# A change to a kernel

A Trainium2 kernel in raw Bass. Each change is traced through the code before it is run; then its result is given, and at the end why.

## The inputs

From the reference program:

~~~python
D_MODEL = 1024
BATCH = 1
SEQ = 512
DEPTH = 2
CHUNK = 64
N_META = 16
N_A_LAYERS = DEPTH // 2
N_B_LAYERS = DEPTH - N_A_LAYERS
D_RNN = 3 * D_MODEL // 2
N_LRU_BLOCKS = 16
LRU_BLOCK = D_RNN // N_LRU_BLOCKS
LRU_C = 8.0
CONV_A_WIDTH = 4
N_FOX_HEADS = 16
FOX_HEAD_DIM = D_MODEL // N_FOX_HEADS
Q_BLOCK = 128
D_FF = ((8 * D_MODEL // 3 + 255) // 256) * 256
CONV_F_WIDTH = 3
DN_ALPHA = (2 * DEPTH) ** 0.25
DN_BETA = (8 * DEPTH) ** -0.25
LN_EPS = 1e-5
SSD_D_INNER = D_MODEL
SSD_HEADDIM = 64
SSD_HEADS = SSD_D_INNER // SSD_HEADDIM
SSD_GROUPS = 2
SSD_STATE = 128
SSD_CONV = 5
SSD_CHUNK = 128
MLSTM_D = D_MODEL
MLSTM_HEADS = 8
MLSTM_HEADDIM = MLSTM_D // MLSTM_HEADS
MLSTM_CHUNK = 128
GLA_HEADS = 4
GLA_DK = D_MODEL // 2
GLA_DV = D_MODEL
GLA_HEAD_DK = GLA_DK // GLA_HEADS
GLA_HEAD_DV = GLA_DV // GLA_HEADS
GLA_RANK = 16
GLA_TAU = 16.0
GLA_CHUNK = 64
FFN_DIM = 11 * D_MODEL // 4
FFN_CONV = 3
NORM_EPS = 1e-6
SSD_XBC = SSD_D_INNER + 2 * SSD_GROUPS * SSD_STATE
def setup_inputs(seed=0):
    out = dict(first_inputs(seed))
    for name, value in second_inputs(seed + 1).items():
        if name != "x":
            out[name + "_2"] = value
    return out
def setup_inputs(seed=0):
    import zlib
    import numpy as np
    out = dict(_drawn_inputs(seed))
    spreads = {}
    factors = {'a_b_r': 25.186, 'a_b_i': 8.0, 'ab_ig_bias_2': 8.0}
    for name, (base, spread) in spreads.items():
        noise = np.random.default_rng([zlib.crc32(name.encode()), seed]).standard_normal(out[name].shape)
        drawn = base * np.exp(spread * noise) if base else spread * noise
        out[name] = jnp.asarray(drawn.astype(out[name].dtype))
    for name, factor in factors.items():
        out[name] = (out[name] * factor).astype(out[name].dtype)
    return out
~~~

## The kernel

This version passes the check below. Parts that the changes do not touch are left out, as marked.

~~~python
from contextlib import ExitStack
import concourse.bass as bass
from concourse import mybir
import numpy as np
F32 = mybir.dt.float32
ALU = mybir.AluOpType
ACT = mybir.ActivationFunctionType
AXX = mybir.AxisListType.X
ds = bass.ds
P = 128
D = 1024
KD = D // P
META = 16
SEQ = 512
T1 = META + SEQ
T2 = SEQ
# ... lines 17 to 20 left out
NF = DFF // P
SLOTS = 4
BUFS = 4
# ... lines 24 to 26 left out
UNITS = {}
# ... lines 28 to 33 left out
N_UNITS = _u
COLS = {}
# ... lines 36 to 66 left out
    def loop(self, i, per, begin=0):
        self.n -= begin * per
        self.start, self.per, self.begin = self.n, per, begin
        self.at = i * per
    def end(self, trips):
        assert self.n - self.start == self.per, ("per", self.n - self.start)
        self.n += (trips - 1 + self.begin) * self.per
        self.at = 0
def build(nc, x_t, units, cols, gate_w2, out):
    ctx = ExitStack()
    with ctx:
# ... lines 78 to 81 left out
        X = sb("residual", [P, KD, T1])
        Z = sb("stream", [P, KD, T1])
        A = sb("acts", [P, NF, T1])
        W = sb("w_ring", [P, SLOTS, KD, P])
        PAR = sb("params", [P, N_COLS])
        ID = sb("identity", [P, P])
        ONES = sb("ones", [P, P])
        MEANW = sb("mean_weights", [P, 3, P])
# ... lines 90 to 94 left out
        SMALL = sb("small", [P, 192])
        SCR = sb("scratch", [P, 20200])
        PS = ctx.enter_context(nc.psum_tensor("psum", [P, 8, 512], F32))
        PSF = PS[:, :, :].rearrange("p b c -> p (b c)")
        SQ_AT = 0
        def scratch(at, *shape):
            n = int(np.prod(shape))
            v = SCR[:, at:at + n]
            if len(shape) == 2:
                v = v.rearrange("p (a b) -> p a b", a=shape[0])
            if len(shape) == 3:
                v = v.rearrange("p (a b c) -> p a b c", a=shape[0], b=shape[1])
            return v
        def ps_tile(bank, T, rows=P):
# ... lines 109 to 113 left out
        def col(name, k=0, rows=P):
            if isinstance(k, int):
                return PAR[0:rows, COLS[name] + k:COLS[name] + k + 1]
            return PAR[0:rows, ds(k + COLS[name], 1)]
# ... lines 118 to 120 left out
        tile_free = sem("tile_free")
# ... lines 122 to 133 left out
        def S(name):
            if name not in sems:
                sems[name] = sem(name)
            return sems[name]
# ... lines 138 to 166 left out
        def product_done(i, b, p, q, before=0):
# ... lines 168 to 170 left out
        def copy_done(i, b, n, q, before=0):
            return i * 8 + (8 * (b + 1 - before) + 2 * (n - 1) + q + 1)
        def add_done(i, b, what, q, before=0):
# ... lines 174 to 198 left out
        TILES = {}
# ... lines 200 to 226 left out
                def tile(j):
                    buffer_free("fox", i, 4, j, 4)
                    s = unit(UNITS["fox"], i, 4, j)
                    if j == 2:
                        chunks = [(1, 0, 0, META)] + [(0, P * q, META + P * q, P) for q in range(4)]
                        gemm_tokens(bank(j), s, h, chunks).then_inc(tile_full, 1)
                    else:
                        gemm(bank(j), [(s, 0, KD)], h, T1).then_inc(tile_full, 1)
# ... lines 235 to 297 left out
        def fox_act(act, c, full):
# ... lines 299 to 306 left out
            with act.Fori(0, KD) as i:
# ... lines 308 to 321 left out
                def scaled(n):
# ... lines 323 to 327 left out
                    nc.scalar.activation(fx_o[0:qn, 64 * hh:64 * hh + 64], PS[0:qn, 2, 64 * hh:64 * hh + 64], ACT.Copy,
                                         scale=fx_rs[0:qn, n % 4:n % 4 + 1]).then_inc(S("fx_on"), 1)
                for n, (ch, hh) in enumerate(STEPS):
# ... lines 331 to 336 left out
                    nc.scalar.activation(fx_p[0:qn, n % 2, 0:ke], PSF[0:qn, base:base + ke], ACT.Exp, bias=fx_nm[0:qn, n % 2:n % 2 + 1],
                                         accum_out=fx_sum[0:qn, n % 2:n % 2 + 1]).then_inc(S("fx_exp"), 1)
# ... lines 339 to 396 left out
        NC4 = T2 // P
# ... lines 398 to 422 left out
        def quarters(ap):
            return ap.rearrange("p (j c) -> p j c", j=NC4)
# ... lines 425 to 434 left out
        def ssd_pe(pe, unit, buffer_free, gemm, gemm_tokens, h):
# ... lines 436 to 447 left out
            def tile(name, t):
                buffer_free(name, 0, 0, t, 2)
                s = unit(UNITS[name], 0, 0, t)
                gemm((TILES[name] + t) % 2, [(s, 0, KD)], h, T2).then_inc(tile_full, 1)
# ... lines 452 to 465 left out
            for d, upto in ((0, LOWER), (1, UPPER)):
                half = slice(32 * d, 32 * d + 32)
# ... lines 468 to 473 left out
            for d, rest in ((0, AFTER), (1, PRIOR)):
                half = slice(32 * d, 32 * d + 32)
# ... lines 476 to 556 left out
            def within(hd):
# ... lines 558 to 573 left out
                half = slice(64 * hh, 64 * hh + 64)
# ... lines 575 to 595 left out
        def ssd_act(act, c, full):
# ... lines 597 to 605 left out
            def silu(q):
                act.wait_ge(S("sd_conv"), q + 1)
                if q < 4:
                    dst = sd_b[:, q, :] if q < 2 else sd_c[:, q - 2, :]
# ... lines 610 to 654 left out
            for hd in range(16):
# ... lines 656 to 658 left out
                for d in range(2):
                    for j in range(NC4):
                        at = T2 * d + P * j
                        fall = a.activation(sd_e[:, hd % 2, at:at + P], PS[:, 2 + 2 * (hd % 2) + d, P * j:P * j + P], ACT.Relu,
                                            bias=mx_cs[:, j, 32 * d + hd:32 * d + hd + 1], scale=-1.0)
# ... lines 664 to 678 left out
        def conv_rest(dve, c, b, w0, signal):
            w = lambda k: PAR[:, w0 + k:w0 + k + 1]
            for k in range(1, 5):
                ins = nc.vector.scalar_tensor_tensor(out=sd_y[:, b, :], in0=sd_xp[:, b, k:k + T2], scalar=w(k), in1=sd_y[:, b, :],
# ... lines 683 to 686 left out
        def ssd_dve(dve, c, log1p_of_exp):
# ... lines 688 to 702 left out
            for d in range(2):
                cols_ = slice(32 * d, 32 * d + 16)
                ins = v.scalar_tensor_tensor(out=la[:, :, cols_], in0=dt_cols[:, :, cols_], scalar=-1.0, in1=over(mx_nega[:, 16 * d:16 * d + 16], 16),
                                             op0=ALU.mult, op1=ALU.mult)
            ins.then_inc(S("mx_la"), 1)
            for q in range(12):
                dve.wait_ge(S("sd_tap"), q + 1)
                conv_rest(dve, c, q % 2, COLS["ab_conv"] + 6 * (8 + q if q < 4 else q - 4), "sd_conv")
                if q == 4:
# ... lines 712 to 714 left out
                    for d in range(2):
                        ins = v.tensor_tensor(g_cols[:, :, 32 * d:32 * d + 8], x[:, :, 32 * d + 24:32 * d + 32], mx_cs[:, :, 32 * d + 16:32 * d + 24],
                                              ALU.subtract)
                    ins.then_inc(S("mx_g"), 1)
                if q == 6:
                    for g in range(2):
                        dve.wait_ge(S("sd_cbp"), g + 1)
                        for d, keep in ((0, LOWER), (1, UPPER)):
                            v.tensor_tensor(quarters(sd_cbm[:, g, d, :]), quarters(PS[:, 2 + g, :]), over(keep[:, :], P), ALU.mult).then_inc(S("sd_cbm"), 1)
# ... lines 724 to 730 left out
            for d in range(2):
                own = slice(32 * d, 32 * d + 8)
                ins = v.tensor_tensor(fl_cols[:, :, own], quarters(PS[:, 5, 0:256])[:, :, own], mx_cs[:, :, 32 * d + 16:32 * d + 24], ALU.add)
            ins.then_inc(S("mx_fm"), 1)
# ... lines 735 to 742 left out
            def state(n):
# ... lines 744 to 754 left out
                v.tensor_tensor(now, now, psum, ALU.add).then_inc(S("sd_h"), 1)
# ... lines 756 to 769 left out
            def with_dt(p):
# ... lines 771 to 775 left out
                for d in range(2):
                    at = 32 * d + 2 * p
                    ins = v.tensor_tensor(four(sd_xdt[p % 2][:, d, :, :]), four(sd_xt[:, :, P * p:P * p + P]),
                                          dt_cols[:, :, at:at + 2].rearrange("p j (h o) -> p j h o", o=1).to_broadcast([P, NC4, 2, 64]), ALU.mult)
                ins.then_inc(S("sd_xdt"), 1)
# ... lines 781 to 784 left out
            def output(p):
# ... lines 786 to 788 left out
                dve.wait_ge(tile_free, BUFS + TILES["ssd"] + 8 + p + 1)
                v.tensor_tensor(y, y, A[:, 8 + p, 0:T2], ALU.mult).then_inc(S("sd_out"), 1)
# ... lines 791 to 799 left out
        def ssd_norm(dve, c):
            v = nc.vector
            for g in range(2):
                dve.wait_ge(S("sd_std"), g + 1)
                c(v.reciprocal(sd_rms[:, g, :], sd_rms[:, g, :]))
                for k in range(4 * g, 4 * g + 4):
                    v.scalar_tensor_tensor(out=A[:, k, 0:T2], in0=A[:, k, 0:T2], scalar=col("ssd_norm", k), in1=sd_rms[:, g, :],
                                           op0=ALU.mult, op1=ALU.mult).then_inc(S("sd_norm"), 1)
        def ssd_pool(pool, c):
            g_ = nc.gpsimd
            c(g_.tensor_tensor(sd_sel[0:48, :], ID[0:48, 0:16], ID[0:48, 32:48], ALU.add))
            g_.tensor_tensor(AFTER, UPPER[:, :], ID[:, :], ALU.subtract)
            g_.tensor_tensor(PRIOR, LOWER[:, :], ID[:, :], ALU.subtract)
            g_.tensor_copy(SD_PICK, sd_sel[0:48, :].rearrange("p (h o) -> p h o", o=1).to_broadcast([48, 16, P])).then_inc(S("sd_consts"), 1)
# ... lines 814 to 817 left out
        def mlstm_tile(pe, unit, buffer_free, gemm, gemm_tokens, h, i, j):
            buffer_free("mlstm", i, 4, j, 2)
            s = unit(UNITS["mlstm"], i, 4, j)
            bank = (TILES["mlstm"] + j) % 2
# ... lines 822 to 825 left out
        def mlstm_pe(pe, unit, buffer_free, gemm, gemm_tokens, h):
            tile = lambda i, j: mlstm_tile(pe, unit, buffer_free, gemm, gemm_tokens, h, i, j)
            def head(i, more):
# ... lines 829 to 835 left out
                pe.wait_ge(tile_free, i * 4 + (BUFS + TILES["mlstm"] + 2))
# ... lines 837 to 848 left out
                pe.wait_ge(tile_free, i * 4 + (BUFS + TILES["mlstm"] + 4))
# ... lines 850 to 861 left out
                for t in range(NC4):
                    mm = nc.tensor.transpose(PS[:, 2, P * t:P * t + P], ml_h[:, t, :], ID[:, :])
                mm.then_inc(S("ml_ot"), 1)
            with pe.Fori(0, 7) as i:
# ... lines 866 to 869 left out
        def mlstm_act(act, c, full):
            a = nc.scalar
            act.wait_ge(S("ml_ones"), 1)
            with act.Fori(0, 8) as i:
                bank = lambda j: (TILES["mlstm"] + j) % 2
                full("mlstm", i, 4, 0)
                a.activation(ml_q, PS[:, bank(0), :], ACT.Copy).then_inc(tile_free, 1)
                full("mlstm", i, 4, 1)
                a.activation(ml_k, PS[:, bank(1), :], ACT.Copy, scale=float(P) ** -0.5).then_inc(tile_free, 1)
                for q in range(8):
# ... lines 880 to 882 left out
                    a.activation(ml_d[:, d, j, lo:hi], ml_d[:, d, j, lo:hi], ACT.Exp).then_inc(S("ml_exp"), 1)
                full("mlstm", i, 4, 2)
                a.activation(ml_v[:, :, 0:P], PS[:, bank(2), :].rearrange("p (j c) -> p j c", j=4), ACT.Copy).then_inc(tile_free, 1)
                full("mlstm", i, 4, 3)
                a.activation(ml_o, PS[:, bank(3), :].rearrange("p (j c) -> p j c", j=4), ACT.Sigmoid).then_inc(tile_free, 1)
                for t in range(NC4):
                    act.wait_ge(S("ml_h"), i * 4 + (t + 1))
                    a.activation(ml_sq, ml_h[:, t, :], ACT.Square, accum_out=ml_ss[:, t:t + 1]).then_inc(S("ml_sum"), 1)
                    act.wait_ge(S("ml_sum"), i * 4 + (t + 1))
                a.activation(ml_ss, ml_ss, ACT.Sqrt, bias=SMALL[:, 181:182], scale=1.0 / P).then_inc(S("ml_std"), 1)
                act.wait_ge(S("ml_ot"), i + 1)
                a.activation(A[:, i + 8, 0:T2], PS[:, 2, :], ACT.Copy, scale=col("mlstm_norm", i)).then_inc(S("ml_out"), 1)
        def mlstm_dve(dve, c):
            v = nc.vector
            v.memset(ml_v[:, :, P:P + 1], 1.0).then_inc(S("ml_ones"), 1)
            def head(i, first):
                for q in range(8):
# ... lines 900 to 903 left out
                    v.tensor_scalar(ml_d[:, d, j, lo:hi], PS[:, 2 + d, lo:hi], g_cols[:, j, ds(i + 32 * d, 1)], 0.0,
                                    ALU.add, ALU.min).then_inc(S("ml_arg"), 1)
# ... lines 906 to 913 left out
                for t in range(NC4):
# ... lines 915 to 918 left out
                    for d in range(2):
                        c(v.scalar_tensor_tensor(out=ml_ad[:, d:d + 1], in0=ml_nd[:, d:d + 1], scalar=fl_cols[:, t, ds(i + 32 * d, 1)],
                                                 in1=den[d], op0=ALU.max, op1=ALU.max))
                    c(v.reciprocal(ml_ad, ml_ad))
                    c(v.tensor_scalar(ml_h[:, t, :], PS[:, bank, 0:P], ml_ad[:, 0:1], None, ALU.mult))
                    c(v.scalar_tensor_tensor(out=ml_h[:, t, :], in0=PS[:, bank, 256:256 + P], scalar=ml_ad[:, 1:2], in1=ml_h[:, t, :],
                                             op0=ALU.mult, op1=ALU.add))
                    v.tensor_tensor(ml_h[:, t, :], ml_h[:, t, :], ml_o[:, t, :], ALU.mult).then_inc(S("ml_h"), 1)
                dve.wait_ge(S("ml_std"), i + 1)
                c(v.reciprocal(ml_ss, ml_ss))
                for t in range(NC4):
                    ins = v.tensor_scalar(ml_h[:, t, :], ml_h[:, t, :], ml_ss[:, t:t + 1], None, ALU.mult)
                    if t < NC4 - 1:
                        c(ins)
                ins.then_inc(S("ml_hn"), 1)
            head(0, True)
            with dve.Fori(1, 8) as i:
                c.loop(i, 4 * (1 + 2 + 1 + 2) + 1 + 3, begin=1)
                head(i, False)
            c.end(7)
        def mlstm_pool(pool, c):
            pool.wait_ge(S("sd_out"), 8)
            with pool.Fori(0, 8) as i:
                pool.wait_ge(S("ml_bcast"), i + 1)
                nc.gpsimd.tensor_tensor(ml_m[0:40, :], ML_NEG_M[0:40, :], sd_sel[0:40, ds(i, 1)].to_broadcast([40, T2]), ALU.mult).then_inc(S("ml_rm"), 1)
                for q in range(8):
                    j, d = divmod(q, 2)
                    pool.wait_ge(S("ml_exp"), i * 8 + (q + 1))
                    own = ml_d[:, d, j, P * j:P * j + P]
                    nc.gpsimd.tensor_tensor(own, own, (LOWER, UPPER)[d][:, :], ALU.mult).then_inc(S("ml_mask"), 1)
# ... lines 949 to 959 stand in the diff
        GSTEPS = [[(0, q, q + 1) for q in range(NG - 1)], [(1, q, q - 1) for q in range(NG - 1, 0, -1)]]
        GSTEPS = [s for pair in zip(*GSTEPS) for s in pair]
# ... lines 962 to 967 stand in the diff
            gemm(TILES["gla_pre"] % 2, [(s, 0, KD)], h, T2, 0, 48, ready=lambda k: when("glain", "x", k + 1)).then_inc(tile_full, 1)
            def tile(t):
# ... lines 970 to 989 stand in the diff
                    for j in range(NC4):
                        mm = nc.tensor.transpose(PS[:, 4 + d, P * j:P * j + P], gl_ke[:, d, P * j:P * j + P], ID[:, :])
                    mm.then_inc(S("gl_kp"), 1)
                for d in range(2):
                    for ch in range(NG):
# ... lines 995 to 1075 stand in the diff
            for d, at in ((0, 0), (1, GC - 1)):
                c(v.memset(gl_reset[:, d, :].rearrange("p (a b) -> p a b", b=GC)[:, :, at:at + 1], 0.0))
            for d, keep in ((0, LOWER), (1, UPPER)):
# ... lines 1079 to 1129 stand in the diff
            for q in range(4):
                sp.dma_start(X[:, 2 * q:2 * q + 2, :], x_t[:, 2 * q:2 * q + 2, :]).then_inc(x_loaded[q], 16)
            sp.dma_start(PAR[:, :], cols).then_inc(loaded, 16)
            for b in range(1, SLOTS):
                sp.dma_start(W[:, b, :, :], units[b]).then_inc(w_full[b], 16)
            sp.dma_start(gl_w2[:, :], gate_w2).then_inc(w2_loaded, 16)
            for n in range(SLOTS, N_UNITS):
                sp.wait_ge(*slot_left(n - SLOTS))
                sp.dma_start(W[:, n % SLOTS, :, :], units[n]).then_inc(w_full[n % SLOTS], 16)
            sp.wait_ge(*when("ffn3", "x", KD))
            sp.dma_start(out, X[:, :, META:T1]).then_inc(out_done, 16)
            sp.wait_ge(out_done, 16)
        @block.tensor
        def _(pe):
            def unit(base, i, per, j):
                u = base + j
                slot = u % SLOTS
                if isinstance(i, int):
                    pe.wait_ge(w_full[slot], 16 * ((u + i * per) // SLOTS + 1))
                else:
                    pe.wait_ge(w_full[slot], i * (16 * (per // SLOTS)) + 16 * (u // SLOTS + 1))
                return slot
            def buffer_free(name, i, per, j, bufs):
                pe.wait_ge(tile_free, i * per + (TILES[name] + j + 1 + BUFS - bufs))
            def gemm(bank, slots, rhs, T, m0=0, m1=P, last=True, ready=None):
                for slot, first, count in slots:
                    s = slot if isinstance(slot, int) else slot()
                    for b, t, n in parts(T):
# ... lines 1158 to 1166 left out
            def gemm_tokens(bank, slot, h, chunks):
                for b, c, t, rows in chunks:
                    for k in range(KD):
                        mm = nc.tensor.matmul(PS[0:rows, bank + b, c:c + P], h(k)[:, t:t + rows], W[:, slot, k, :],
                                              start=(k == 0), stop=(k == KD - 1))
                        if k == 0 and (b, c, t, rows) == chunks[-1]:
# ... lines 1173 to 1180 left out
            def quads(i, b, u0, h, T, chunk, src, ready=None):
                H = T // 2
                for p, q in PRODUCTS:
# ... lines 1184 to 1216 left out
                    for k in range(h):
                        if ready and q == 0 and p in (1, 2):
                            pe.wait_ge(*ready(k + (h if p == 2 else 0)))
                        mm = nc.tensor.matmul(out, weights(k), moving(k), start=(p in (1, 2, 5) and k == 0), stop=(k == h - 1),
                                              skip_group_check=(p != 2))
                    mm.then_inc(q_product, 1)
            def down(name, u0, b, chunk, T):
                for c, count in enumerate(KS[name]):
                    with pe.Fori(0, 2) as i:
                        quads(i, b + 2 * c, u0 + KD * c, count // 2, T, chunk + c, lambda k, t, e, c=c: A[:, KD * c + k, t:e])
            def projection(name, T):
                pe.wait_ge(tile_free, BUFS + TILES[name])
                down(name, UNITS[name], BODIES[name], CHUNKS[name], T)
            def norm(name, T, centred, summed=False):
                if centred:
                    pe.wait_ge(tile_free, BUFS + {"lru": TILES["ffn0"], "ffn0": TILES["fox_f"], "fox": TILES["ffn1"], "ffn1": TILES["ssd_pre"]}[name])
                    pe.wait_ge(*when(name, "zsum", KD - 1))
                    for b, t, n in parts(T):
                        mm = nc.tensor.matmul(PS[:, b, 0:n], MEANW[:, 0, :], NORM_MU[:, t:t + n], start=True, stop=True)
                    mm.then_inc(shared("mean", name), 1)
                if summed:
                    pe.wait_ge(tile_free, BUFS + {"mix": TILES["ffn2"], "ffn2": TILES["gla_pre"], "gla": TILES["ffn3"], "ffn3": TILES["end"]}[name])
                    pe.wait_ge(*when(name, "sqsum", KD - 1))
                    nc.tensor.matmul(PS[:, 2, 0:T], MEANW[:, 0, :], NORM_MU[:, 0:T], start=True, stop=True).then_inc(shared("var", name), 1)
                    return
                for k in range(KD):
                    pe.wait_ge(*when(name, "sq", k + 1))
                    for b, t, n in parts(T):
                        mm = nc.tensor.matmul(PS[:, 2 + b, 0:n], MEANW[:, 0, :], A[:, k, t:t + n], start=(k == 0), stop=(k == KD - 1))
                mm.then_inc(shared("var", name), 1)
            def ffn(n, T, h, before):
                name = f"ffn{n}"
                normed = lambda k: when(before, "x", k + 1)
                pe.wait_ge(tile_free, BUFS + TILES[name])
                with pe.Fori(0, NF // 2) as i:
# ... lines 1252 to 1257 left out
            with pe.Fori(0, 4) as i:
# ... lines 1259 to 1310 left out
        def _(act):
            c = Chain(act, s_act)
            credit(act, "ml_out")
            act.sem_inc(tile_free, BUFS)
            act.sem_inc(q_copied, 8)
            def full(name, i, per, j):
                act.wait_ge(tile_full, i * per + (TILES[name] + j + 1))
            def copies(i, b, T):
                H = T // 2
                for n, p, what in ((1, 1, "11"), (2, 6, "12"), (3, 7, "22")):
                    for q in range(2):
                        act.wait_ge(q_product, product_done(i, b, p, q))
                        act.wait_ge(q_added, add_done(i, b, what, q, before=1))
                        nc.scalar.activation(kept(q, n, H), quad_bank(q, p, H), ACT.Copy).then_inc(q_copied, 1)
            def down(name, b, T):
                H = T // 2
                for c in range(len(KS[name])):
                    with act.Fori(0, 2) as i:
                        copies(i, b + 2 * c, T)
                        for q in range(2):
                            act.wait_ge(q_product, product_done(i, b + 2 * c, 4, q))
                            act.wait_ge(q_added, add_done(i, b + 2 * c, "12", q, before=1))
                            nc.scalar.activation(kept(q, 4, H), quad_bank(q, 4, H), ACT.Copy).then_inc(q_copied, 1)
# ... lines 1334 to 1336 left out
            def squares(name, T):
                if T == T2:
                    norm_of = {"mix_out": "mix", "gla_out": "gla"}.get(name, name)
                    for k in range(KD):
                        act.wait_ge(q_added, z_ready(norm_of, k))
                        nc.scalar.activation(scratch(SQ_AT, KD, T2)[:, k, :], Z[:, k, 0:T2], ACT.Square).then_inc(shared("sq", norm_of), 1)
            def norm(name, T, src, centred, ready, ready_n, eps):
                if centred:
                    act.wait_ge(*when(name, "mean", 1))
                    nc.scalar.activation(sv(NORM_MU[:, 0:T], T), ps_tile(0, T), ACT.Copy).then_inc(shared("mu", name), 1)
                spare = 96 + NORMS.index(name)
                nc.scalar.activation(SMALL[:, spare:spare + 1], SMALL[:, eps:eps + 1], ACT.Sqrt)
                for k in range(KD if ready else 0):
                    act.wait_ge(ready, ready_n(k))
                    nc.scalar.activation(A[:, k, 0:T], src(k), ACT.Square).then_inc(shared("sq", name), 1)
                act.wait_ge(*when(name, "var", 1))
                nc.scalar.activation(sv(NORM_R[:, 0:T], T), ps_tile(2, T), ACT.Sqrt, bias=SMALL[:, eps:eps + 1]).then_inc(shared("std", name), 1)
                if centred:
                    for k in range(KD):
                        act.wait_ge(*when(name, "sc", k + 1))
                        nc.scalar.activation(X[:, k, :], Z[:, k, :], ACT.Identity, bias=bias_col(name, k)).then_inc(shared("x", name), 1)
            def bias_col(name, k):
                return {"lru": col("ln1_b", k), "ffn0": col("ln2_b", k), "fox": col("ln1_b", 8 + k), "ffn1": col("ln2_b", 8 + k)}[name]
            def ffn(n, T):
# ... lines 1361 to 1363 left out
                par = COLS[name]
                nc.scalar.activation(SMALL[:, 110 + n:111 + n], SMALL[:, 182:183], ACT.Gelu_apprx_tanh)
                act.wait_ge(*when(name, "pad", 1))
                with act.Fori(0, NF // 2) as i:
                    copies(i, b, T)
                    def tap(j):
                        w0 = 16 * i + (par + 8 * (j // 2) + 4 * (j % 2))
                        nc.scalar.activation(y[:, j, 0:T], xp[:, j, 0:T], ACT.Identity, bias=PAR[:, ds(w0 + 3, 1)],
                                             scale=PAR[:, ds(w0, 1)]).then_inc(shared("tap", name), 1)
# ... lines 1373 to 1393 left out
            with act.Fori(0, 4) as i:
                c.loop(i, 3)
                act.wait_ge(S("lru_act"), i * 3 + 1)
                for j in range(3):
# ... lines 1398 to 1401 left out
                    nc.scalar.activation(rc[:, j, :], xp[:, j, 0:T1], ACT.Identity, bias=PAR[:, ds(w0 + 4, 1)],
                                         scale=PAR[:, ds(w0, 1)]).then_inc(S("lru_tap"), 1)
# ... lines 1404 to 1407 left out
                for g, dst, b in ((0, r, "a_br"), (1, ig, "a_bi")):
                    for j in range(3):
                        full("lru", i, 12, 4 + 3 * g + j)
                        nc.scalar.activation(sv(dst[:, j, :], T1), ps_tile(2 * ((4 + 3 * g + j) % 4), T1), ACT.Sigmoid,
                                             bias=col(b, i * 3 + j)).then_inc(tile_free, 1)
# ... lines 1413 to 1449 left out
        def _(dve):
# ... lines 1451 to 1464 left out
            def moving(chunk, n, h, src, H, T):
                first, second = lambda a, z: src(0, h, a, z), lambda a, z: src(h, 2 * h, a, z)
                t = lambda m: combo(chunk, m, h)[:, :, 0:H]
                if n == 1:
                    if chunk >= 2:
                        dve.wait_ge(q_product, product_done(0, CHUNK_LAST[chunk - 2], 3, 1))
                    ins = v.tensor_tensor(t(1), first(H, T), first(0, H), ALU.subtract)
                if n == 2:
                    dve.wait_ge(q_moving, moving_ready(chunk, 1))
                    ins = v.tensor_tensor(t(2), second(H, T), t(1), ALU.subtract)
                if n == 3:
                    ins = v.tensor_tensor(t(3), second(H, T), first(H, T), ALU.subtract)
                if n == 4:
                    dve.wait_ge(q_moving, moving_ready(chunk, 2))
                    ins = v.tensor_tensor(t(4), second(0, H), t(2), ALU.subtract)
# ... lines 1480 to 1482 left out
            def down(name, T):
                H, chunk = T // 2, CHUNKS[name] + (name in FFNS)
                b = BODIES[name] + (NF // 2 if name in FFNS else 0)
                for part in range(len(KS[name])):
# ... lines 1487 to 1490 left out
                    with dve.Fori(0, 2) as i:
# ... lines 1492 to 1495 left out
                        for what, p, n in (("22", 5, 3), ("11", 2, 1), ("21", 4, 4), ("12", 3, 2)):
                            for q in range(2):
                                m, t = 2 * q + (what[0] == "2"), H * (what[1] == "2")
                                z, x, add = Z[:, i * 4 + m, t:t + H], X[:, i * 4 + m, t:t + H], kept(q, n, H)
# ... lines 1500 to 1555 left out
            def ffn(n, T, before):
# ... lines 1557 to 1559 left out
                par = COLS[name]
# ... lines 1561 to 1668 left out
        def _(pool):
# ... lines 1670 to 1796 left out
        for w, c0, n, into in ((ab, dt0 + 16 * d, 16, 32 * d), (ab, gates0 + 16 + 8 * d, 8, 32 * d + 16), (ab, gates0 + 8 * d, 8, 32 * d + 24)):
# ... lines 1798 to 1875 left out
~~~

## The check

Each version is built for the chip and then run in the instruction-level simulator with its race detector on. The run must end, and the outputs must be finite and agree with the reference within bounds. A version can fail by a data race, a semaphore race, a deadlock, NaN or inf, wrong values, a read of memory that it has not written, or a refusal by the build. The simulator fills memory that was never written with NaN and refuses most reads of bytes that still belong to an earlier tile.

## Change 1, to the kernel above

~~~diff
--- before.py
+++ after.py
@@ -949,11 +949,11 @@
         GC = 64
         NG = T2 // GC
         GLA_HEADS = 4
-        gl_q, gl_k, gl_v, gl_sr = scratch(0, T2), scratch(512, T2), scratch(1024, NC4, 256), scratch(2048, 2, T2)
+        gl_q, gl_k, gl_v, gl_sr = scratch(0, T2), scratch(512, T2), scratch(1024, NC4, 256), scratch(2048, NC4, 256)
         gl_x, gl_ab, gl_bc = scratch(3072, 2, T2), scratch(4096, 2, T2), scratch(5120, 2, T2)
         gl_qi, gl_ki, gl_ke = scratch(6144, 2, T2), scratch(7168, 2, T2), scratch(8192, 2, T2)
         gl_kt, gl_dec, gl_st = scratch(9216, 2, NC4, P), scratch(10240, 2, NG), scratch(10256, 2, NG, 256)
-        gl_att, gl_o, gl_sq, gl_rn = scratch(14352, 2, NC4, GC), scratch(14864, 2, T2), scratch(15888, 2, T2), scratch(16912, T2)
+        gl_att, gl_y, gl_sq, gl_ss = scratch(14352, 2, NC4, GC), scratch(14864, NC4, 256), scratch(15888, NC4, 256), scratch(16912, NC4)
         gl_reset, gl_lr, gl_ws = scratch(17424, 2, T2), scratch(18448, T2), scratch(19472, P)
         gl_w2 = sb("gate_w2_sb", [48, T2])
         gl_mask = scratch(19600, 2, GC)
@@ -962,6 +962,13 @@
         NST = len(GSTEPS)
         def gl_rows(ch):
             return slice(GC * (ch % 2), GC * (ch % 2) + GC)
+        GPLACE = []
+        for _, ch, _ in GSTEPS:
+            own = [q for q, (bank, _, _) in enumerate(GPLACE) if bank == ch % 2]
+            GPLACE.append((ch % 2, len(own) % 2, own[-2] if len(own) > 1 else None))
+        def gl_u(q):
+            bank, half, _ = GPLACE[q]
+            return PS[:, 2 + bank, 256 * half:256 * half + 256]
         def gla_pe(pe, unit, buffer_free, gemm, gemm_tokens, h):
             pe.wait_ge(tile_free, BUFS + TILES["gla_pre"])
             s = unit(UNITS["gla_pre"], 0, 0, 0)
@@ -970,20 +977,34 @@
                 buffer_free("gla", 0, 0, t, 2)
                 s = unit(UNITS["gla"], 0, 0, t)
                 bank = (TILES["gla"] + t) % 2
-                if t % 6 in (2, 3):
+                if t % 6 >= 2:
                     gemm_tokens(bank, s, h, [(0, P * q, P * q, P) for q in range(NC4)]).then_inc(tile_full, 1)
                 else:
                     gemm(bank, [(s, 0, KD)], h, T2).then_inc(tile_full, 1)
-            tile(0)
-            tile(1)
-            for n in range(GLA_HEADS):
-                pe.wait_ge(S("gl_out"), 2 * n + 1)
+            def logits(n):
                 pe.wait_ge(S("gl_ws"), n + 1)
+                if n > 0:
+                    pe.wait_ge(S("gl_st"), NST * n)
                 apart(pe)
                 for d in range(2):
                     mm = nc.tensor.matmul(PS[:, 2 + d, :], gl_ws[32 * d:32 * d + 16, :], gl_lr[32 * d:32 * d + 16, :], start=True, stop=True)
                 mm.then_inc(S("gl_lg"), 1)
-                for j in range(2, 6):
+            def turn_y(n):
+                pe.wait_ge(S("gl_y"), n + 1)
+                pe.wait_ge(S("gl_lx"), min(2 * n + 4, 2 * GLA_HEADS))
+                for a in range(2):
+                    for j in range(NC4):
+                        mm = nc.tensor.transpose(PS[:, 2 + a, P * j:P * j + P], gl_y[:, j, P * a:P * a + P], ID[:, :])
+                    mm.then_inc(S("gl_yt"), 1)
+            tile(0)
+            tile(1)
+            for n in range(GLA_HEADS):
+                pe.wait_ge(S("gl_zero"), 1)
+                logits(n)
+                tile(6 * n + 2)
+                if n > 0:
+                    turn_y(n - 1)
+                for j in range(3, 6):
                     tile(6 * n + j)
                 pe.wait_ge(S("gl_in"), 2 * n + 2)
                 for d in range(2):
@@ -995,81 +1016,81 @@
                         mm = nc.tensor.matmul(PS[gl_rows(ch), 6 + d, GC * (ch // 2):GC * (ch // 2) + GC], gl_ki[:, d, GC * ch:GC * ch + GC],
                                               gl_qi[:, d, GC * ch:GC * ch + GC], start=True, stop=True)
                     mm.then_inc(S("gl_att"), 1)
-                pe.wait_ge(S("gl_kt"), 2 * n + 2)
-                pe.wait_ge(tile_free, BUFS + TILES["gla"] + 6 * n + 6)
-                for q, (d, ch, to) in enumerate(GSTEPS):
-                    if q >= 2:
-                        pe.wait_ge(S("gl_st"), NST * n + q - 1)
-                    nc.tensor.matmul(PS[:, 2 + q % 2, 0:256], gl_kt[gl_rows(ch), d, ch // 2, :], gl_v[gl_rows(ch), ch // 2, :],
-                                     start=True, stop=True).then_inc(S("gl_u"), 1)
                 if n + 1 < GLA_HEADS:
                     tile(6 * n + 6)
-                pe.wait_ge(S("gl_am"), 2 * n + 2)
-                pe.wait_ge(S("gl_st"), NST * (n + 1))
-                for a in range(2):
-                    for par in range(2):
-                        for ch in range(par, NG, 2):
-                            dst = PS[:, (4, 7)[par] + a * (1, -1)[par], GC * (ch // 2):GC * (ch // 2) + GC]
-                            ds_ = [d for d in range(2) if (ch > 0 if d == 0 else ch < NG - 1)]
-                            for d in range(2):
-                                nc.tensor.matmul(dst, gl_v[gl_rows(ch), ch // 2, P * a:P * a + P], gl_att[gl_rows(ch), d, ch // 2, :],
-                                                 start=(d == 0), stop=False)
-                            for d in ds_:
-                                mm = nc.tensor.matmul(dst, gl_st[:, d, ch, P * a:P * a + P], gl_qi[:, d, GC * ch:GC * ch + GC],
-                                                      start=False, stop=(d == ds_[-1]))
-                    mm.then_inc(S("gl_o"), 1)
-                for a in range(2):
-                    pe.wait_ge(S("gl_sq"), 2 * n + a + 1)
-                    mm = nc.tensor.matmul(PS[:, 2, :], MEANW[:, 2, :], gl_sq[:, a, :], start=(a == 0), stop=(a == 1))
-                mm.then_inc(S("gl_ms"), 1)
+                pe.wait_ge(S("gl_kt"), 2 * n + 2)
+                pe.wait_ge(S("gl_out"), 2 * n + 1)
+                pe.wait_ge(tile_free, BUFS + TILES["gla"] + 6 * n + 4)
+                for q, (d, ch, to) in enumerate(GSTEPS):
+                    if GPLACE[q][2] is not None:
+                        pe.wait_ge(S("gl_st"), NST * n + GPLACE[q][2] + 1)
+                    nc.tensor.matmul(gl_u(q), gl_kt[gl_rows(ch), d, ch // 2, :],
+                                     gl_v[gl_rows(ch), ch // 2, :], start=True, stop=True).then_inc(S("gl_u"), 1)
                 if n + 1 < GLA_HEADS:
                     tile(6 * n + 7)
+                pe.wait_ge(S("gl_am"), n + 1)
+                for ch in range(NG):
+                    nc.tensor.matmul(PS[gl_rows(ch), 4 + ch // 2, 0:256], gl_att[gl_rows(ch), 0, ch // 2, :], gl_v[gl_rows(ch), ch // 2, :],
+                                     start=True, stop=False)
+                pe.wait_ge(S("gl_st"), NST * (n + 1))
+                for ch in range(NG):
+                    into = [d for d in range(2) if (ch > 0 if d == 0 else ch < NG - 1)]
+                    for d in into:
+                        mm = nc.tensor.matmul(PS[gl_rows(ch), 4 + ch // 2, 0:256], gl_qi[:, d, GC * ch:GC * ch + GC], gl_st[:, d, ch, :],
+                                              start=False, stop=(d == into[-1]), skip_group_check=True)
+                    if ch % 2 == 1:
+                        mm.then_inc(S("gl_o"), 1)
+            turn_y(GLA_HEADS - 1)
             pe.wait_ge(S("gl_out"), 8 + 1)
         def gla_act(act, c, full):
             a_ = nc.scalar
             full("gla_pre", 0, 0, 0)
             act.wait_ge(S("gl_zero"), 1)
             a_.activation(gl_lr[0:48, :], PS[0:48, TILES["gla_pre"] % 2, :], ACT.Copy).then_inc(tile_free, 1)
-            with act.Fori(0, 2) as i:
-                c.loop(i, 4)
-                for b in range(2):
-                    bank = lambda j: (TILES["gla"] + j) % 2
-                    act.wait_ge(S("gl_out"), i * 4 + 2 * b + 1)
-                    full("gla", i, 12, 6 * b)
-                    a_.activation(gl_q, PS[:, bank(0), :], ACT.Copy, scale=float(P) ** -0.5).then_inc(tile_free, 1)
-                    full("gla", i, 12, 6 * b + 1)
-                    a_.activation(gl_k, PS[:, bank(1), :], ACT.Copy).then_inc(tile_free, 1)
-                    act.wait_ge(S("gl_lg"), i * 2 + (b + 1))
-                    for d in range(2):
-                        a_.activation(gl_x[:, d, :], PS[:, 2 + d, :], ACT.Identity, bias=col("gate_b", i * 2 + (b + 4 * d))).then_inc(S("gl_lx"), 1)
-                    for d in range(2):
-                        act.wait_ge(S("gl_abs"), i * 4 + (2 * b + d + 1))
-                        c(a_.activation(gl_ab[:, d, :], gl_ab[:, d, :], ACT.Exp, scale=-1.0))
-                        a_.activation(gl_ab[:, d, :], gl_ab[:, d, :], ACT.Ln, bias=SMALL[:, 182:183]).then_inc(S("gl_ln"), 1)
-                    for a in range(2):
-                        full("gla", i, 12, 6 * b + 2 + a)
-                        a_.activation(gl_v[:, :, P * a:P * a + P], PS[:, bank(2 + a), :].rearrange("p (j c) -> p j c", j=4), ACT.Copy).then_inc(tile_free, 1)
-                    for d in range(2):
-                        act.wait_ge(S("gl_cum"), i * 4 + (2 * b + d + 1))
-                        a_.activation(gl_qi[:, d, :], gl_bc[:, d, :], ACT.Exp, scale=1.0 / 16)
-                        a_.activation(gl_ki[:, d, :], gl_bc[:, d, :], ACT.Exp, scale=-1.0 / 16).then_inc(S("gl_exp"), 1)
-                    for a in range(2):
-                        full("gla", i, 12, 6 * b + 4 + a)
-                        a_.activation(gl_sr[:, a, :], PS[:, bank(4 + a), :], ACT.Silu).then_inc(tile_free, 1)
-                    for d in range(2):
-                        act.wait_ge(S("gl_kp"), i * 4 + (2 * b + d + 1))
-                        a_.activation(gl_kt[:, d, :, :], PS[:, 4 + d, :].rearrange("p (j c) -> p j c", j=4), ACT.Copy).then_inc(S("gl_kt"), 1)
-                    for a in range(2):
-                        act.wait_ge(S("gl_o"), i * 4 + (2 * b + a + 1))
-                        for par in range(2):
-                            o = a_.activation(gl_o[:, a, :].rearrange("p (j r c) -> p r j c", j=4, r=2)[:, par],
-                                              PS[:, (4, 7)[par] + a * (1, -1)[par], 0:256].rearrange("p (j c) -> p j c", j=4), ACT.Copy)
-                        o.then_inc(S("gl_oc"), 1)
-                        act.wait_ge(S("gl_oc"), i * 4 + (2 * b + a + 1))
-                        a_.activation(gl_sq[:, a, :], gl_o[:, a, :], ACT.Square).then_inc(S("gl_sq"), 1)
-                    act.wait_ge(S("gl_ms"), i * 2 + (b + 1))
-                    a_.activation(gl_rn, PS[:, 2, :], ACT.Sqrt, bias=SMALL[:, 181:182]).then_inc(S("gl_std"), 1)
-            c.end(2)
+            bank = lambda j: (TILES["gla"] + j) % 2
+            def query_key(n):
+                full("gla", 0, 0, 6 * n)
+                a_.activation(gl_q, PS[:, bank(0), :], ACT.Copy, scale=float(P) ** -0.5).then_inc(tile_free, 1)
+                full("gla", 0, 0, 6 * n + 1)
+                a_.activation(gl_k, PS[:, bank(1), :], ACT.Copy).then_inc(tile_free, 1)
+            def finish(n):
+                for a in range(2):
+                    act.wait_ge(S("gl_yt"), 2 * n + a + 1)
+                    a_.activation(A[:, 2 * n + a, 0:T2], PS[:, 2 + a, :], ACT.Copy, scale=col("gla_norm", 2 * n + a)).then_inc(S("gl_out"), 1)
+            query_key(0)
+            for n in range(GLA_HEADS):
+                act.wait_ge(S("gl_lg"), n + 1)
+                for d in range(2):
+                    a_.activation(gl_x[:, d, :], PS[:, 2 + d, :], ACT.Identity, bias=col("gate_b", n + 4 * d)).then_inc(S("gl_lx"), 1)
+                for d in range(2):
+                    act.wait_ge(S("gl_abs"), 2 * n + d + 1)
+                    a_.activation(gl_ab[:, d, :], gl_ab[:, d, :], ACT.Exp, scale=-1.0).then_inc(S("gl_ex"), 1)
+                for d in range(2):
+                    act.wait_ge(S("gl_ex"), 2 * n + d + 1)
+                    a_.activation(gl_ab[:, d, :], gl_ab[:, d, :], ACT.Ln, bias=SMALL[:, 182:183]).then_inc(S("gl_ln"), 1)
+                for a in range(2):
+                    full("gla", 0, 0, 6 * n + 2 + a)
+                    a_.activation(gl_v[:, :, P * a:P * a + P], quarters(PS[:, bank(2 + a), :]), ACT.Copy).then_inc(tile_free, 1)
+                    if a == 0 and n > 0:
+                        finish(n - 1)
+                for d in range(2):
+                    act.wait_ge(S("gl_cum"), 2 * n + d + 1)
+                    a_.activation(gl_qi[:, d, :], gl_bc[:, d, :], ACT.Exp, scale=1.0 / 16)
+                    a_.activation(gl_ki[:, d, :], gl_bc[:, d, :], ACT.Exp, scale=-1.0 / 16).then_inc(S("gl_exp"), 1)
+                for a in range(2):
+                    full("gla", 0, 0, 6 * n + 4 + a)
+                    a_.activation(gl_sr[:, :, P * a:P * a + P], quarters(PS[:, bank(4 + a), :]), ACT.Silu).then_inc(tile_free, 1)
+                for d in range(2):
+                    act.wait_ge(S("gl_kp"), 2 * n + d + 1)
+                    a_.activation(gl_kt[:, d, :, :], quarters(PS[:, 4 + d, :]), ACT.Copy).then_inc(S("gl_kt"), 1)
+                if n + 1 < GLA_HEADS:
+                    query_key(n + 1)
+                for j in range(NC4):
+                    act.wait_ge(S("gl_o"), NC4 * n + j + 1)
+                    a_.activation(gl_sq[:, j, :], PS[:, 4 + j, 0:256], ACT.Square, accum_out=gl_ss[:, j:j + 1]).then_inc(S("gl_sq"), 1)
+                act.wait_ge(S("gl_sq"), NC4 * (n + 1))
+                a_.activation(gl_ss, gl_ss, ACT.Sqrt, bias=SMALL[:, 181:182], scale=1.0 / 256).then_inc(S("gl_std"), 1)
+            finish(GLA_HEADS - 1)
         def gla_dve(dve, c):
             v = nc.vector
             c(v.memset(gl_reset[:, :, :], 1.0))
@@ -1079,51 +1100,51 @@
                 for par in range(2):
                     r = slice(GC * par, GC * par + GC)
                     c(v.tensor_copy(gl_mask[r, d, :], keep[r, r]))
-            v.memset(gl_rn, 0.0).then_inc(S("gl_zero"), 1)
+            v.memset(gl_y[:, :, :], 0.0).then_inc(S("gl_zero"), 1)
             dve.wait_ge(w2_loaded, 16)
-            with dve.Fori(0, 2) as i:
-                c.loop(i, 2 * (2 * 1 + 2 * 3 + 1 + 2))
-                for b in range(2):
-                    v.tensor_copy(gl_ws[0:48, :], gl_w2[0:48, ds(i * 256 + P * b, P)]).then_inc(S("gl_ws"), 1)
-                    for d in range(2):
-                        dve.wait_ge(S("gl_lx"), i * 4 + (2 * b + d + 1))
-                        v.scalar_tensor_tensor(out=gl_ab[:, d, :], in0=gl_x[:, d, :], scalar=-1.0, in1=gl_x[:, d, :], op0=ALU.mult,
-                                               op1=ALU.max).then_inc(S("gl_abs"), 1)
-                    for d in range(2):
-                        dve.wait_ge(S("gl_ln"), i * 4 + (2 * b + d + 1))
-                        c(v.scalar_tensor_tensor(out=gl_x[:, d, :], in0=gl_x[:, d, :], scalar=0.0, in1=gl_ab[:, d, :], op0=ALU.min, op1=ALU.subtract))
-                        rev = (1, -1)[d]
-                        v.tensor_tensor_scan(gl_bc[:, d, ::rev], gl_reset[:, d, ::rev], gl_x[:, d, ::rev], 0.0, ALU.mult, ALU.add).then_inc(S("gl_cum"), 1)
-                    for d in range(2):
-                        dve.wait_ge(S("gl_exp"), i * 4 + (2 * b + d + 1))
-                        end = (GC - 1, 0)[d]
-                        chunks = lambda ap: ap.rearrange("p (a b) -> p a b", b=GC)
-                        c(v.tensor_copy(gl_dec[:, d, :], chunks(gl_qi[:, d, :])[:, :, end]))
-                        c(v.tensor_tensor(gl_qi[:, d, :], gl_qi[:, d, :], gl_q, ALU.mult))
-                        c(v.tensor_tensor(gl_ki[:, d, :], gl_ki[:, d, :], gl_k, ALU.mult))
-                        v.tensor_tensor(chunks(gl_ke[:, d, :]), chunks(gl_ki[:, d, :]), gl_dec[:, d, :].rearrange("p (a b) -> p a b", b=1).to_broadcast([P, NG, GC]),
-                                        ALU.mult).then_inc(S("gl_in"), 1)
-                    for d in range(2):
-                        dve.wait_ge(S("gl_att"), i * 4 + (2 * b + d + 1))
-                        v.tensor_tensor(gl_att[:, d, :, :], PS[:, 6 + d, 0:256].rearrange("p (a b) -> p a b", b=GC),
-                                        gl_mask[:, d, :].rearrange("p (a b) -> p a b", a=1).to_broadcast([P, NC4, GC]), ALU.mult).then_inc(S("gl_am"), 1)
-                    for q, (d, ch, to) in enumerate(GSTEPS):
-                        dve.wait_ge(S("gl_u"), i * (2 * NST) + (NST * b + q + 1))
-                        u = PS[:, 2 + q % 2, 0:256]
-                        if q < 2:
-                            ins = v.tensor_copy(gl_st[:, d, to, :], u)
-                        else:
-                            dve.wait_ge(S("gl_st"), i * (2 * NST) + (NST * b + q - 1))
-                            ins = v.scalar_tensor_tensor(out=gl_st[:, d, to, :], in0=gl_st[:, d, ch, :], scalar=gl_dec[:, d, ch:ch + 1], in1=u,
-                                                         op0=ALU.mult, op1=ALU.add)
-                        ins.then_inc(S("gl_st"), 1)
-                    dve.wait_ge(S("gl_std"), i * 2 + (b + 1))
-                    c(v.reciprocal(gl_rn, gl_rn))
-                    for a in range(2):
-                        k = i * 4 + (2 * b + a)
-                        c(v.scalar_tensor_tensor(out=gl_o[:, a, :], in0=gl_o[:, a, :], scalar=col("gla_norm", k), in1=gl_rn, op0=ALU.mult, op1=ALU.mult))
-                        v.tensor_tensor(A[:, k, 0:T2], gl_o[:, a, :], gl_sr[:, a, :], ALU.mult).then_inc(S("gl_out"), 1)
-            c.end(2)
+            chunks = lambda ap: ap.rearrange("p (a b) -> p a b", b=GC)
+            v.tensor_copy(gl_ws[0:48, :], gl_w2[0:48, 0:P]).then_inc(S("gl_ws"), 1)
+            for n in range(GLA_HEADS):
+                for d in range(2):
+                    dve.wait_ge(S("gl_lx"), 2 * n + d + 1)
+                    v.scalar_tensor_tensor(out=gl_ab[:, d, :], in0=gl_x[:, d, :], scalar=-1.0, in1=gl_x[:, d, :], op0=ALU.mult,
+                                           op1=ALU.max).then_inc(S("gl_abs"), 1)
+                if n + 1 < GLA_HEADS:
+                    v.tensor_copy(gl_ws[0:48, :], gl_w2[0:48, P * (n + 1):P * (n + 2)]).then_inc(S("gl_ws"), 1)
+                for d in range(2):
+                    dve.wait_ge(S("gl_ln"), 2 * n + d + 1)
+                    c(v.scalar_tensor_tensor(out=gl_x[:, d, :], in0=gl_x[:, d, :], scalar=0.0, in1=gl_ab[:, d, :], op0=ALU.min, op1=ALU.subtract))
+                    rev = (1, -1)[d]
+                    v.tensor_tensor_scan(gl_bc[:, d, ::rev], gl_reset[:, d, ::rev], gl_x[:, d, ::rev], 0.0, ALU.mult, ALU.add).then_inc(S("gl_cum"), 1)
+                for d in range(2):
+                    dve.wait_ge(S("gl_exp"), 2 * n + d + 1)
+                    end = (GC - 1, 0)[d]
+                    c(v.tensor_copy(gl_dec[:, d, :], chunks(gl_qi[:, d, :])[:, :, end]))
+                    v.tensor_tensor(gl_qi[:, d, :], gl_qi[:, d, :], gl_q, ALU.mult)
+                    c(v.tensor_tensor(gl_ki[:, d, :], gl_ki[:, d, :], gl_k, ALU.mult))
+                    v.tensor_tensor(chunks(gl_ke[:, d, :]), chunks(gl_ki[:, d, :]), gl_dec[:, d, :].rearrange("p (a b) -> p a b", b=1).to_broadcast([P, NG, GC]),
+                                    ALU.mult).then_inc(S("gl_in"), 1)
+                for d in range(2):
+                    dve.wait_ge(S("gl_att"), 2 * n + d + 1)
+                    c(v.tensor_tensor(gl_att[:, d, :, :], PS[:, 6 + d, 0:256].rearrange("p (a b) -> p a b", b=GC),
+                                      gl_mask[:, d, :].rearrange("p (a b) -> p a b", a=1).to_broadcast([P, NC4, GC]), ALU.mult))
+                v.tensor_tensor(gl_att[:, 0, :, :], gl_att[:, 0, :, :], gl_att[:, 1, :, :], ALU.add).then_inc(S("gl_am"), 1)
+                for q, (d, ch, to) in enumerate(GSTEPS):
+                    dve.wait_ge(S("gl_u"), NST * n + q + 1)
+                    u = gl_u(q)
+                    if q < 2:
+                        ins = v.tensor_copy(gl_st[:, d, to, :], u)
+                    else:
+                        dve.wait_ge(S("gl_st"), NST * n + q - 1)
+                        ins = v.scalar_tensor_tensor(out=gl_st[:, d, to, :], in0=gl_st[:, d, ch, :], scalar=gl_dec[:, d, ch:ch + 1], in1=u,
+                                                     op0=ALU.mult, op1=ALU.add)
+                    ins.then_inc(S("gl_st"), 1)
+                dve.wait_ge(S("gl_std"), n + 1)
+                c(v.reciprocal(gl_ss, gl_ss))
+                for j in range(NC4):
+                    ins = v.scalar_tensor_tensor(out=gl_y[:, j, :], in0=PS[:, 4 + j, 0:256], scalar=gl_ss[:, j:j + 1], in1=gl_sr[:, j, :],
+                                                 op0=ALU.mult, op1=ALU.mult)
+                ins.then_inc(S("gl_y"), 1)
         @block.sync
         def _(sp):
             sp.dma_start(W[:, 0, :, :], units[0]).then_inc(w_full[0], 16)
~~~

### Trace

1. The diff in order.
- Scratch: `gl_sr`, `gl_y` and `gl_sq` become [NC4, 256]. `gl_ss` (4 columns) replaces `gl_rn`.
- `GPLACE` and `gl_u` place the state updates in halves of banks 2 and 3.
- PE: tiles 4 and 5 of each head use `gemm_tokens`. `logits` and `turn_y` are new. Updates use `gl_u(q)`, and outputs are token-major in banks 4 to 7.
- ACT: unrolled, with `query_key`, `finish`, `gl_ex`, and squares with `accum_out`. It now writes `A` and increments `gl_out`.
- DVE: unrolled. The two masked halves are added, `gl_y` is formed from PSUM, and `gl_zero` follows a `gl_y` memset.

2. Scratch extents. `gl_sr` is 2048 to 3071, `gl_y` 14864 to 15887, `gl_sq` 15888 to 16911, and `gl_ss` 16912 to 16915. `gl_reset` starts at 17424. Nothing overlaps, and no pool grows.

3. Token-major tiles. The out rows are 128 tokens and the columns are 128 features, so ACT reads `quarters(PS[:, bank(4 + a), :])` into `gl_sr[:, :, P*a:P*a+P]`. This matches `gl_v` and the later `gl_y[:, j, :]`. Tile order stays 0,1,2,...,7, so the weight ring keeps its unit order.

4. Can `logits(n)` overwrite banks 2 and 3 too early? For n = 1 it waits `gl_st` >= 14 (NST is 14), after DVE has consumed every update of head 0. `turn_y(0)` then waits `gl_y` >= 1 and `gl_lx` >= 4, so both logits of head 1 have been copied out. `turn_y(3)` waits `gl_lx` >= min(10, 8) = 8, the real final count. Updates of head 1 wait `gl_out` >= 3: the start credit plus two `finish(0)` increments. The credit line itself is left out; the removed ACT wait for `gl_out` >= 1 already depended on it. Banks 2 and 3 are handed over cleanly between these users.

5. Is there a cycle? In head 1, PE issues `logits(1)`, tile 8, `turn_y(0)`, then tile 9. ACT copies the logits, frees tile 8, runs `finish(0)`, then frees tile 9. Tile 9 needs only tile 7 freed, which `query_key(1)` did in head 0. Tile 10 needs tile 8 freed, which precedes `finish(0)`. DVE makes `gl_y` before it asks for `gl_lx` of head 1. Every producer comes ahead of its waiter here.

6. Reuse of buffers.
- `query_key(n+1)` overwrites `gl_q` after `gl_kp` 2n+2. PE raises that after `gl_in` 2n+2, so DVE has finished with `gl_q` and `gl_k`.
- `gl_sr` and `gl_ss` of head n are rewritten only after `finish(n-1)`, which follows `gl_y`.
- `gl_ws` is rewritten after `gl_lx` 2n+2, so PE has read it.
- The uncounted multiply into `gl_qi` precedes the counted `gl_ki` and `gl_ke` operations on the same FIFO queue. The following DVE operations use other bytes, and PE waits on `gl_in`.

7. Output accumulation. For ch = 0 the first matmul writes rows 0 to 63 of bank 4, and ch = 1 writes rows 64 to 127. Per the Trainium skill's "PSUM — Partial Sum Buffer", a starting matmul clears the bits of one bank over the quadrants it writes, so the two starts leave each other alone. The `gl_qi` by `gl_st` products then add with start=False. Chunk 0 takes d = 1 only, chunk 7 takes d = 0 only, and middle chunks take both. `gl_o` rises once per finished bank, 4 per head, and ACT waits 4n+j+1. Earlier users of these banks close through `gl_kt` (4, 5) and `gl_am` (6, 7).

8. Arithmetic. `accum_out` sums 256 squares, and the Sqrt uses scale 1/256 plus epsilon. The DVE reciprocal and multiply by `gl_sr` follow, and the transposed copy applies `gla_norm` per feature. The masked attention halves share `gl_v`, so adding them first preserves the sum.

9. State updates. `GSTEPS` begins (0,0,1), (1,7,6), (0,1,2), (1,6,5), (0,2,3), (1,5,4), so ch % 2 runs 0,1,1,0,0,1. `GPLACE` is then: q0 (0,0,None), q1 (1,0,None), q2 (1,1,None), q3 (0,1,None), q4 (0,0,0), q5 (1,0,1). In PSUM, q0 is bank 2 columns 0 to 255 and q3 is bank 2 columns 256 to 511.

10. Does anything keep PE out of a bank that DVE is reading? DVE reads q0 from bank 2 once `gl_u` >= 1. PE guards only with `if GPLACE[q][2] is not None`, which is false for q1, q2 and q3. So q3's write to bank 2 can run during DVE's `tensor_copy` of q0 from bank 2, and q2 against q1 in bank 3 likewise. At q4 PE waits `gl_st` >= 1, which covers q0 only, and writes half 0 of bank 2 while q3 may be being read from half 1. In a middle trip q7 waits for q3 while q4, its neighbour in bank 2, is unread. The last trips follow the same own[-2] rule. Bytes never overlap unordered, but banks do.

11. The replaced code used bank `2 + q % 2` and waited `gl_st` for q-2, the previous user of the whole bank. That wait went with the hunk. The Trainium skill's "PSUM — Partial Sum Buffer" states that a TensorE write and a VectorE access on one bank and quadrant at once collide even at disjoint columns, and that guards must be by bank. Both accesses span all 128 partitions, so no quadrant split helps.

12. Remaining place: `finish` moves the `A` write from DVE to ACT. PE's closing wait is `gl_out` >= 9, which 1 + 8 increments meet. Other readers of `A` in the next projection sit in lines left out, so nothing is concluded about them.

13. Weighing. Reuse of bytes, counts and shapes close. An open item is the half-bank placement: from head 0, q2 and q3 are written beside DVE reads of the same banks with no ordering. The forecast is a PSUM bank conflict, with some doubt over whether the detector judges disjoint columns by bank.

Verdict before the run: it fails with a data race (chance of passing: 45 in 100).

### Result

The version failed with a data race.

~~~text
PsumBankConflict: PSUM bank conflict (core 0): DVE READ(psum) and the earlier PE WRITE(psum) both use PSUM bank 2, partitions 0-31, and nothing orders them: the earlier instruction is PE instruction #6881 and engine DVE is only synchronized with PE instructions through #6878.
Prior Instruction I-5422 :  PE Matmult out=[dt.float32@psum_set+1280:[[4096, 128], [1, 256]]] in=[dt.float32@scratch_set+1792:[[20200, 64], [1, 256]], dt.float32@scratch_set+10112:[[20200, 64], [1, 128]]] start_tensor_calc=True stop_tensor_calc=True tile_size=(64, 128) tile_position=(0, 0)  update:S[gl_u]++1
Current Instruction I-14254 : DVE TensorCopy wait:S[gl_u]>=1 out=[dt.float32@scratch_set+10512:[[20200, 128], [1, 256]]] in=[dt.float32@psum_set+1024:[[4096, 128], [1, 256]]]  update:S[gl_st]++1
~~~

## Why change 1 failed

Another version passed the same check. Against the failing version:

~~~diff
--- before.py
+++ after.py
@@ -962,13 +962,6 @@
         NST = len(GSTEPS)
         def gl_rows(ch):
             return slice(GC * (ch % 2), GC * (ch % 2) + GC)
-        GPLACE = []
-        for _, ch, _ in GSTEPS:
-            own = [q for q, (bank, _, _) in enumerate(GPLACE) if bank == ch % 2]
-            GPLACE.append((ch % 2, len(own) % 2, own[-2] if len(own) > 1 else None))
-        def gl_u(q):
-            bank, half, _ = GPLACE[q]
-            return PS[:, 2 + bank, 256 * half:256 * half + 256]
         def gla_pe(pe, unit, buffer_free, gemm, gemm_tokens, h):
             pe.wait_ge(tile_free, BUFS + TILES["gla_pre"])
             s = unit(UNITS["gla_pre"], 0, 0, 0)
@@ -1022,22 +1015,22 @@
                 pe.wait_ge(S("gl_out"), 2 * n + 1)
                 pe.wait_ge(tile_free, BUFS + TILES["gla"] + 6 * n + 4)
                 for q, (d, ch, to) in enumerate(GSTEPS):
-                    if GPLACE[q][2] is not None:
-                        pe.wait_ge(S("gl_st"), NST * n + GPLACE[q][2] + 1)
-                    nc.tensor.matmul(gl_u(q), gl_kt[gl_rows(ch), d, ch // 2, :],
+                    if q >= 4:
+                        pe.wait_ge(S("gl_st"), NST * n + q - 3)
+                    nc.tensor.matmul(PS[:, 2 + q % 4, 0:256], gl_kt[gl_rows(ch), d, ch // 2, :],
                                      gl_v[gl_rows(ch), ch // 2, :], start=True, stop=True).then_inc(S("gl_u"), 1)
                 if n + 1 < GLA_HEADS:
                     tile(6 * n + 7)
                 pe.wait_ge(S("gl_am"), n + 1)
+                pe.wait_ge(S("gl_st"), NST * (n + 1))
                 for ch in range(NG):
                     nc.tensor.matmul(PS[gl_rows(ch), 4 + ch // 2, 0:256], gl_att[gl_rows(ch), 0, ch // 2, :], gl_v[gl_rows(ch), ch // 2, :],
-                                     start=True, stop=False)
-                pe.wait_ge(S("gl_st"), NST * (n + 1))
+                                     start=True, stop=True)
                 for ch in range(NG):
                     into = [d for d in range(2) if (ch > 0 if d == 0 else ch < NG - 1)]
                     for d in into:
                         mm = nc.tensor.matmul(PS[gl_rows(ch), 4 + ch // 2, 0:256], gl_qi[:, d, GC * ch:GC * ch + GC], gl_st[:, d, ch, :],
-                                              start=False, stop=(d == into[-1]), skip_group_check=True)
+                                              start=False, stop=True, skip_group_check=True)
                     if ch % 2 == 1:
                         mm.then_inc(S("gl_o"), 1)
             turn_y(GLA_HEADS - 1)
@@ -1131,7 +1124,7 @@
                 v.tensor_tensor(gl_att[:, 0, :, :], gl_att[:, 0, :, :], gl_att[:, 1, :, :], ALU.add).then_inc(S("gl_am"), 1)
                 for q, (d, ch, to) in enumerate(GSTEPS):
                     dve.wait_ge(S("gl_u"), NST * n + q + 1)
-                    u = gl_u(q)
+                    u = PS[:, 2 + q % 4, 0:256]
                     if q < 2:
                         ins = v.tensor_copy(gl_st[:, d, to, :], u)
                     else:
~~~

The message names the q = 3 matmul and the q = 0 copy of the state updates. The PE write at psum+1280 is bank 2, columns 256 to 511; its operands at scratch+1792 and +10112 are `gl_v` and `gl_kt` for d = 1, ch = 6. DVE's TensorCopy reads psum+1024, the other half of bank 2, and writes `gl_st` for d = 0, to = 1.

`GPLACE` is (0, 0, None) for q0 and (0, 1, None) for q3, so `if GPLACE[q][2] is not None` skips PE's wait. DVE waits only `gl_u` >= 1, which covers PE #6878, while q3 is #6881. Nothing orders them. Later steps wait for `own[-2]`, the same half's last user, and leave the bank's latest user open.

The rule comes from the skill page on PSUM and from the message: two engines may not be in one bank and quadrant at once, disjoint columns included.

The repair gives each update a whole bank, `PS[:, 2 + q % 4, 0:256]`, and from q = 4 waits for `NST * n + q - 3`, the read of step q - 4. Moving `NST * (n + 1)` ahead of the attention matmuls keeps them off banks 4 and 5 until those reads end. This is a cure for the bank conflict.

A chip is exposed too: the page reports PSUM_COLLISION and mostly wrong reads when such accesses coincide. Not run on a chip here.

The trace in hindsight. The forecast was right. Step 10 decided it: it found q3 writing bank 2 with no wait during DVE's `tensor_copy` of q0, the very pair the message names. Step 9's placements recount correctly through q5, and step 11 correctly names the lost wait for q-2. The result settles step 13's doubt: the detector does judge disjoint columns by bank. The further pairs in step 10, such as q2 beside q1 in bank 3, follow from the same code but are not in the message. Step 4 leaned on a left-out line for the `gl_out` start credit, and step 12 left other readers of `A` open for the same reason.

To carry over. When a change packs two PSUM tiles into one bank, check that each PE write waits for the bank's most recent reader on another engine, not only for the last reader of its own half.
